# A change to a kernel

A Trainium2 kernel in raw Bass. Each change is traced through the code before it is run; then its result is given, and at the end why.

## The inputs

From the reference program:

~~~python
D_MODEL = 1024
BATCH = 1
SEQ = 512
DEPTH = 2
GRID_W = 64
NA_HEADS = 8
NA_HEAD_DIM = 64
NA_WIN_ROWS = 8
NA_WIN_COLS = 16
MLA_HEADS = 8
MLA_Q_RANK = 256
MLA_KV_RANK = 128
MLA_NOPE_DIM = 64
MLA_ROPE_DIM = 32
MLA_V_DIM = 64
ROPE_THETA = 10000.0
D_FF = 4 * D_MODEL
Q_BLOCK = 128
NORM_EPS = 1e-6
NA_WIDTH = NA_HEADS * NA_HEAD_DIM
MLA_WIDTH = MLA_HEADS * MLA_V_DIM
IN_SIZES = (NA_WIDTH, NA_WIDTH, NA_WIDTH, MLA_Q_RANK, MLA_KV_RANK, MLA_ROPE_DIM, 2 * D_MODEL)
IN_COLS = sum(IN_SIZES)
RPB_ROWS = 2 * NA_WIN_ROWS - 1
RPB_COLS = 2 * NA_WIN_COLS - 1
DEPTH_2 = 1
HEAD_DIM = 64
MIX_WIDTH = D_MODEL
GROUP_WIDTH = MIX_WIDTH // 4
CONV_WIDTH = 3
POOL_WINDOWS = (2, 4, 8, 16)
POOL_GROUP = GROUP_WIDTH // len(POOL_WINDOWS)
DSA_HEADS = GROUP_WIDTH // HEAD_DIM
IDX_HEADS = 8
IDX_DIM = 64
DSA_TOPK_MAX = 256
MOBA_HEADS = GROUP_WIDTH // HEAD_DIM
MOBA_BLOCK = 256
MOBA_TOPB_MAX = 3
REL_BUCKETS = 32
REL_MAX_DIST = 128
N_ATTN_HEADS = DSA_HEADS + MOBA_HEADS
def setup_inputs(seed=0):
    out = dict(first_inputs(seed))
    for name, value in second_inputs(seed + 1).items():
        if name != "x":
            out[name + "_2"] = value
    return out
def setup_inputs(seed=0):
    import zlib
    import numpy as np
    out = dict(_drawn_inputs(seed))
    spreads = {}
    factors = {'b_gate': 8.0,
     'rpb': 7.759,
     'g_q': 8.0,
     'g_kv': 3.471,
     'pool_scale_2': 3.005,
     'g_ple_2': 23.337}
    for name, (base, spread) in spreads.items():
        noise = np.random.default_rng([zlib.crc32(name.encode()), seed]).standard_normal(out[name].shape)
        drawn = base * np.exp(spread * noise) if base else spread * noise
        out[name] = __import__('jax').numpy.asarray(drawn.astype(out[name].dtype))
    for name, factor in factors.items():
        out[name] = (out[name] * factor).astype(out[name].dtype)
    return out
~~~

## The kernel

This version passes the check below. Parts that the changes do not touch are left out, as marked.

~~~python
from collections import Counter
from contextlib import ExitStack, contextmanager
import numpy as np
import concourse.bass as bass
from concourse import mybir
F32 = mybir.dt.float32
F32R = mybir.dt.float32r
I32 = mybir.dt.int32
ALU = mybir.AluOpType
ACT = mybir.ActivationFunctionType
AX = mybir.AxisListType
P = 128
D = 1024
S = 512
KT = D // P
TT = S // P
DEPTH = 2
CH = 2048
# ... lines 19 to 21 left out
ROWS, COLS = 8, 64
NAH = MLAH = 8
HD = 64
C_Q, C_K, C_V, C_CQ, C_CKV, C_UQ, C_UKV = 0, 2, 4, 6, 7, 8, 9
C_GNA, C_BNA, C_GMLA, C_BMLA, C_OUT, C_FF = 10, 14, 16, 20, 22, 26
FFJ = 4
C_LAYER = C_FF + 8 * FFJ
C2_IX, C2_Z, C2_V, C2_OUT, C2_GU, C2_DOWN, C2_PG, C2_PP, C2_END = 0, 3, 11, 13, 17, 39, 55, 59, 60
H2T = 22
N_CHUNK = DEPTH * C_LAYER + C2_END
ADA_PRO = 4
ADA_LAY = 4
V_GMIX, V_GMLP, V_BG, V_GQ, V_GKV, NV1 = 0, 8, 16, 32, 34, 35
W_GF, W_PRE, W_PS, W_CW, W_MPOST, W_FPRE, W_FPOST, W_PLE, NV2 = 0, 8, 16, 18, 24, 32, 40, 48, 56
M_SHA, M_SCA, M_GA, M_SHM, M_SCM, M_GM = (NV1 + 8 * i for i in range(6))
class View:
    def __init__(self, eng, made, per, entered):
        self.eng, self.made, self.per, self.entered = eng, made, per, entered
# ... lines 40 to 43 left out
        self.last = False
# ... lines 45 to 51 left out
    def next(self, name, k=1, unit=1):
        self.n[name] += k * unit
        return self.value(name, self.n[name])
    def count(self, name, k):
        return self.value(name, self.n[name] + k)
    def skip(self, name, k=1):
        self.n[name] += k
    def own(self, name):
        return self.value(name, self.p[name])
    def tick(self, name, unit=1):
        frame = 0 if self.l is None else 3 if self.last else 2 if self.j is not None else 1
        self.made[name][frame] += unit
        self.p[name] += unit
        return unit
    @contextmanager
    def layers(self):
        self.n, self.p = Counter(), Counter()
# ... lines 69 to 74 stand in the diff
    @contextmanager
    def ff(self):
        n0, p0 = Counter(self.n), Counter(self.p)
        self.eng.sem_inc(self.entered)
        with self.eng.Fori(0, FFJ) as j:
            self.j = j
            yield
        self.j = None
        self.n, self.p = n0, p0
        for name, (_, _, ff) in self.per.items():
# ... lines 85 to 91 stand in the diff
prod_ready p_in dve_chain fin_out sum_step ada2_used acc_ready vec2_ready half_used bias_step
""".split()
def build(nc, per, a, out):
    made = {n: [0, 0, 0, 0] for n in SIGNALS}
    with ExitStack() as ctx:
        def sem(name):
            return ctx.enter_context(nc.semaphore(name))
        x_in = sem("x_in")
        consts_in = sem("consts_in")
# ... lines 101 to 106 stand in the diff
        lin_out = sem("lin_out")
        sq_ready = sem("sq_ready")
        sq_used = sem("sq_used")
# ... lines 110 to 112 left out
        act_ready = sem("act_ready")
        x_ready = sem("x_ready")
# ... lines 115 to 144 left out
        sems = dict(osplit_ready=osplit_ready, act_ready=act_ready, o_copied=o_copied)
# ... lines 146 to 159 left out
        w_hi = sem("w_hi")
        w_split = sem("w_split")
        mlp_entered = sem("mlp_entered")
# ... lines 163 to 168 left out
        act_hi = fixed("act_hi", [KT, S], F32R)
        act_lo = fixed("act_lo", [KT, S], F32R)
        raw = fixed("raw", [2, CH])
        whi = fixed("whi", [2, CH], F32R)
        wlo = fixed("wlo", [2, CH], F32R)
        ident = fixed("ident", [P])
# ... lines 175 to 177 left out
        rstd = fixed("rstd", [S])
        ssum = fixed("ssum", [S])
        tmp = fixed("tmp", [2, S])
        cur = fixed("cur", [NV1 + 48])
        scl = fixed("scl", [2, KT])
        vec1 = fixed("vec1", [DEPTH, NV1])
        vec2 = fixed("vec2", [NV2])
# ... lines 185 to 192 left out
        iw = fixed("iw", [TT, 8])
        top8 = fixed("top8", [8])
        cosT = fixed("cosT", [S])
        sinT = fixed("sinT", [S])
# ... lines 197 to 199 left out
        def at(name, kb, shape, dt=F32):
            off = arena0 + int(kb * 1024)
            assert off + 4 * int(np.prod(shape)) <= arena_end, (name, kb, arena0, arena_end)
            return nc.alloc_sbuf_tensor_at(name, [P] + shape, dt, offset=off)
        ada = at("ada", 0, [KT, D])
        acc = at("acc", 62, [2, D])
        xin = at("xin", 32, [TT, D])
        cT = at("cT", 49, [KT])
        csig = at("csig", 49.5, [KT])
        posi = at("posi", 50, [S], I32)
# ... lines 210 to 215 stand in the diff
        KTn = at("KTn", 24, [4, S])
        Ve = at("Ve", 32, [TT, S])
        Vo = at("Vo", 40, [3, S])
# ... lines 219 to 229 left out
        craw = at("craw", 56, [3, S])
        cn_hi = at("cn_hi", 62, [3, S], F32R)
        cn_lo = at("cn_lo", 68, [3, S], F32R)
# ... lines 233 to 246 left out
        ik = at("ik", 40, [S])
        V2 = at("V2", 42, [TT, S])
        wide = at("wide", 50, [8, S])
        selm = at("selm", 66, [1152])
        ixr = at("ixr", 70.5, [2, S])
        p2_sb = at("p2_sb", 0, [4, S])
# ... lines 253 to 258 stand in the diff
        poolw = at("poolw", 86, [2, P])
        pcnt = at("pcnt", 74.5, [2, S])
# ... lines 261 to 271 left out
        ps = ctx.enter_context(nc.psum_tensor("ps", [P, 8, 512], F32))
        B_S, B_T, B_O, B_N = 2, 4, 6, 7
# ... lines 274 to 312 left out
        def _(sp):
            v = View(sp, made, per, mlp_entered)
            xv = a["x"].rearrange("o (r c) d -> (o c) r d", r=ROWS)
            for t in range(TT):
                sp.dma_start(xin[:, t, :], xv[16 * t:16 * t + 16]).then_inc(x_in, v.tick("x_in", 16))
            for dst, src in ((ident, "ident"), (ones, "ones"), (namask, "namask"), (vec1, "vec1"),
                             (vec2, "vec2"), (modf, "bada"), (cT, "cT"), (invf, "invf")):
                sp.dma_start(dst if dst is modf else dst[:], a[src]).then_inc(consts_in, v.tick("consts_in", 16))
            sp.dma_start(posi[:], a["positions"].broadcast_to((P, S))).then_inc(pos_in, v.tick("pos_in", 16))
            for k in range(KT):
                sp.dma_start(ada[:, k, :], a["w_ada"][k]).then_inc(ada_landed[k], 16)
            for k in range(2):
                sp.dma_start(raw[:, k, :], a["w_stream"][k]).then_inc(raw_landed[k], 16)
# ... lines 326 to 330 left out
            with sp.Fori(1, N_CHUNK // 2) as i:
                for k in range(2):
                    sp.wait_ge(w_split, 2 * i + (k - 1))
                    sp.dma_start(raw[:, k, :], a["w_stream"][bass.ds(2 * i + k, 1)]
# ... lines 335 to 345 stand in the diff
            sc = nc.scalar
            def split_hi(c):
# ... lines 348 to 357 left out
                sc.activation(whi[:, k, :], raw[:, k, :], ACT.Copy).then_inc(w_hi, 1)
            def evac(i, dst, func=ACT.Copy, rows=slice(0, P), cols=S, **kw):
                act.wait_ge(lin_full, v.next("lin_full"))
                sc.activation(dst, ps[rows, i % 2, 0:cols], func, **kw).then_inc(lin_out, v.tick("lin_out"))
                act.wait_ge(lin_out, v.own("lin_out"))
                v.skip("lin_out")
            def square(t, src):
                if t >= 2:
                    act.wait_ge(sum_step, v.next("sum_step"))
                sc.activation(sq[:, t % 2, :], src, ACT.Square).then_inc(sq_ready, v.tick("sq_ready"))
                if t == KT - 1:
                    act.wait_ge(sum_step, v.next("sum_step", 2))
            def norm(n_tiles, dim, src=None, hi=None, shift=None):
                for t in range(n_tiles if src else 0):
                    if t >= 2:
                        act.wait_ge(sq_used, v.next("sq_used"))
                    sc.activation(sq[:, t % 2, :], src(t), ACT.Square).then_inc(sq_ready, v.tick("sq_ready"))
                act.wait_ge(sq_used, v.next("sq_used", min(2, n_tiles) if src else 1))
                sc.activation(std[:], ps[:, B_N, :], ACT.Sqrt, bias=eps[:, 0:1],
                              scale=1.0 / dim).then_inc(std_ready, v.tick("std_ready"))
                act.wait_ge(std_ready, v.own("std_ready"))
                for t in range(n_tiles if hi else 0):
                    act.wait_ge(scaled_ready, v.next("scaled_ready"))
                    if shift is None:
                        ins = sc.activation(hi(t), tmp[:, t % 2, :], ACT.Copy)
                    else:
                        ins = sc.activation(hi(t), tmp[:, t % 2, :], ACT.Identity, bias=shift(t))
                    ins.then_inc(hi_ready, v.tick("hi_ready"))
# ... lines 386 to 389 left out
            def attend(units, p, pt, sb, n=0, ada0=None):
                for i in range(len(units) + 4):
                    if i < len(units):
# ... lines 393 to 395 left out
                        src = sb[:, i % 2, 0:w] if biased else ps[:, B_S + i % 2, 0:w]
                        sc.activation(p[:, i % 4, 0:w], src, ACT.Exp, bias=nmax[:, i % 4, :],
                                      scale=-1.0 if biased else 1.0,
                                      accum_out=rsum[:, i % 4, :]).then_inc(exp_done, v.tick("exp_done"))
                    u = i - 3
                    if 0 <= u < len(units):
                        w = units[u]["n"]
                        act.wait_ge(pt_full, v.count("pt_full", u + 1))
                        if u >= 2:
                            act.wait_ge(pv_done, v.count("pv_done", u - 1))
                        sc.activation(pt[:, u % 2, 0:w], ps[:, B_T + u % 2, 0:w],
                                      ACT.Copy).then_inc(pt_copied, v.tick("pt_copied"))
                    u = i - 4
                    if units is b2_units and u >= 0 and u % 8 == 7:
                        act.wait_ge(pv_done, v.count("pv_done", u + 1))
                        sc.activation(act_hi[:, (6, 7, 4, 5)[u // 8], :], ps[:, B_O, :],
                                      ACT.Copy).then_inc(o_hi, v.tick("o_hi"))
# ... lines 413 to 421 left out
                v.skip("max_ready", len(units))
                v.skip("pt_full", len(units))
                v.skip("pv_done", len(units))
                act.wait_ge(o_copied, v.next("o_copied", len(units) // 8))
# ... lines 426 to 440 stand in the diff
                     shift=lambda t: cur[:, M_SHA + t:M_SHA + t + 1])
                for h in range(2):
# ... lines 443 to 446 left out
                for c in range(C_Q, C_V):
                    for i in range(2):
                        evac(n, (QT if c < C_K else KTn)[:, 2 * (c % 2) + i, :],
                             scale=HD ** -0.5 if c < C_K else 1.0)
# ... lines 451 to 458 left out
                    act.dma_start(Vo[0:64, o, :], Ve[64:128, o, :]).then_inc(vodd_in, v.tick("vodd_in", 16))
                    act.dma_start(Vo[64:128, o, :], Ve[0:64, o + 1, :]).then_inc(vodd_in, v.tick("vodd_in", 16))
# ... lines 461 to 466 stand in the diff
                        evac(n, rraw[0:64, 2, :], rows=slice(0, 64))
# ... lines 468 to 474 stand in the diff
                    b = ps[:, n % 2, :]
                    sc.activation(qT[0:64, 2 * t, :], b[0:64, :], ACT.Copy, scale=96 ** -0.5)
                    sc.activation(qT[0:64, 2 * t + 1, :], b[64:128, :], ACT.Copy,
                                           scale=96 ** -0.5).then_inc(lin_out, v.tick("lin_out"))
# ... lines 479 to 486 left out
                for t in range(4):
                    act.wait_ge(lin_full, v.next("lin_full"))
                    b = ps[:, n % 2, :]
                    sc.activation(kT[0:64, 2 * t, :], b[0:64, :], ACT.Copy)
                    sc.activation(kT[0:64, 2 * t + 1, :], b[64:128, :], ACT.Copy).then_inc(lin_out, v.tick("lin_out"))
# ... lines 492 to 553 left out
            for dst, src in ((relT, "relT"), (onehot, "onehot"), (poolw, "poolw"), (pcnt, "pcnt"),
                             (caus, "caus")):
                d = dst[0:32] if dst is relT or dst is onehot else dst[:]
                act.dma_start(d, a[src]).then_inc(small2_in, v.tick("small2_in", 16))
            norm(KT, D)
            for t in range(KT):
                act.wait_ge(scaled_ready, v.next("scaled_ready"))
                sc.activation(x[:, t, :].rearrange("p (r c) -> p r c", r=ROWS),
                                       tmp[:, t % 2, :].rearrange("p (c r) -> p r c", r=ROWS),
                                       ACT.Copy).then_inc(permuted, v.tick("permuted"))
# ... lines 564 to 567 left out
            act.wait_ge(lin_full, v.next("lin_full"))
            sc.activation(relrow[0:8, P - 1:P - 1 + S], ps[0:8, 0, :], ACT.Copy).then_inc(lin_out, v.tick("lin_out"))
# ... lines 570 to 575 left out
            norm(KT, D, hi=lambda t: act_hi[:, t, :])
            n = 1
            for c in range(2):
                for i in range(2):
# ... lines 580 to 588 stand in the diff
                t = m // 8 + 1
                act.wait_ge(ix_full, v.next("ix_full"))
                if m >= 2:
# ... lines 592 to 594 left out
            for c in range(8):
                for i in range(2):
                    dst = zc[:, 2 * c + i, :] if c < 4 else zq[:, 2 * c - 8 + i, :]
# ... lines 598 to 603 stand in the diff
                n += 1
            for c in range(2):
                for t in range(TT):
                    evac(n, V2[:, t, 256 * c:256 * c + 256], cols=256)
# ... lines 608 to 611 left out
            for t in range(4):
                sc.activation(act_hi[:, t, :], zc[:, t if t < 2 else 4 + t, :],
                              ACT.Copy).then_inc(hi_ready, v.tick("hi_ready"))
            act.wait_ge(ix_used, v.next("ix_used", 2))
# ... lines 616 to 622 stand in the diff
                evac(n, mixr[:, t, :])
                n += 1
                if t % 2:
# ... lines 626 to 629 left out
            for c in range(H2T):
                act.wait_ge(lin_full, v.next("lin_full"))
                sc.activation(std[:], ps[:, n % 2, :], ACT.Sigmoid)
                sc.activation(sq[:, 0, :], ps[:, n % 2, :], ACT.Copy).then_inc(lin_out, v.tick("lin_out"))
# ... lines 634 to 639 left out
                sc.activation(h2_hi[:, c, :], tmp[:, c % 2, :], ACT.Copy).then_inc(hi_ready, v.tick("hi_ready"))
                act.wait_ge(hi_ready, v.own("hi_ready"))
            for t in range(KT):
                act.wait_ge(half_used, v.next("half_used"))
                split_hi(C2_DOWN + 2 * t + 2)
                act.wait_ge(lin_full, v.next("lin_full"))
# ... lines 646 to 678 left out
        def _(dve):
            v = View(dve, made, per, mlp_entered)
            ve = nc.vector
            def chain(ins):
                ins.then_inc(dve_chain, v.tick("dve_chain"))
                dve.wait_ge(dve_chain, v.own("dve_chain"))
# ... lines 685 to 687 left out
            def norm(n_tiles, src, scale, hi, lo, shift=None):
                dve.wait_ge(std_ready, v.next("std_ready"))
                chain(ve.reciprocal(rstd[:], std[:]))
                for t in range(n_tiles + 1):
                    if t < n_tiles:
                        ve.scalar_tensor_tensor(tmp[:, t % 2, :], src(t), scale(t), rstd[:],
                                                         ALU.mult, ALU.mult).then_inc(scaled_ready, v.tick("scaled_ready"))
                        dve.wait_ge(scaled_ready, v.own("scaled_ready"))
                    if t:
                        dve.wait_ge(hi_ready, v.next("hi_ready"))
                        h = hi(t - 1).bitcast(F32)
                        if shift is None:
                            ins = ve.tensor_tensor(lo(t - 1), tmp[:, (t - 1) % 2, :], h, ALU.subtract)
                        else:
                            ins = ve.scalar_tensor_tensor(lo(t - 1), tmp[:, (t - 1) % 2, :],
                                                          shift(t - 1), h, ALU.add, ALU.subtract)
                        ins.then_inc(act_ready, v.tick("act_ready"))
                        dve.wait_ge(act_ready, v.own("act_ready"))
            def add_square(t):
                dve.wait_ge(sq_ready, v.next("sq_ready"))
                if t == 0:
                    ins = ve.tensor_copy(ssum[:], sq[:, 0, :])
                else:
                    ins = ve.tensor_tensor(ssum[:], ssum[:], sq[:, t % 2, :], ALU.add)
                ins.then_inc(sum_step, v.tick("sum_step"))
                dve.wait_ge(sum_step, v.own("sum_step"))
# ... lines 714 to 729 stand in the diff
                sc = selm[:, s0:s0 + n]
                if m % 16 == 0:
                    chain(ve.tensor_tensor(sc[:, n - P:n], sc[:, n - P:n], caus[:], ALU.add))
                chain(ve.max(top8[:], sc))
# ... lines 734 to 746 left out
            def modulation(summed, h):
                k = h % KT
                dve.wait_ge(ada2_landed[h % 2], v.l * (8 * KT * ADA_LAY) + 16 * (h // 2 + 1))
                if k == 0:
                    if h % (2 * KT):
                        dve.wait_ge(lin_full, v.next("lin_full"))
# ... lines 753 to 760 left out
            def attend(units, p, sb, obuf, summed=None, h0=0):
                for i in range(len(units) + 4):
                    if i < len(units):
# ... lines 764 to 768 left out
                        src = ps[:, B_S + i % 2, 0:n]
                        if u["sel"] is not None:
                            chain(ve.tensor_tensor(sb[:, i % 2, 0:n], src, u["sel"], ALU.add))
                            src = sb[:, i % 2, 0:n]
# ... lines 773 to 783 left out
                    if 0 <= w < len(units):
                        n = units[w]["n"]
                        dve.wait_ge(exp_done, v.count("exp_done", w + 1))
                        chain(ve.reciprocal(rinv[:, w % 4, :], rsum[:, w % 4, :]))
                        ve.tensor_scalar(p[:, w % 4, 0:n], p[:, w % 4, 0:n], rinv[:, w % 4, :], None,
                                         ALU.mult).then_inc(p_ready, v.tick("p_ready"))
                    w = i - 4
                    if w >= 0 and w % 8 == 7:
                        dve.wait_ge(pv_done, v.count("pv_done", w + 1))
# ... lines 793 to 796 left out
                        else:
                            ve.tensor_copy(obuf[:, w // 8, :], ps[:, B_O, :]).then_inc(
# ... lines 799 to 802 left out
                v.skip("s_full", len(units))
                v.skip("exp_done", len(units))
                v.skip("pv_done", len(units))
            ve.memset(eps[:], EPS)
# ... lines 807 to 832 stand in the diff
                for m in range(2):
                    for k in range(KT):
# ... lines 835 to 846 left out
                ve.tensor_tensor(modf[:, bass.ds(16 * i, 16)], ps[:, B_N, 0:16],
                                 modf[:, bass.ds(16 * i, 16)], ALU.add).then_inc(ada_taken, 1)
            dve.wait_ge(ada_taken, ADA_PRO // 2)
            with v.layers():
# ... lines 851 to 855 left out
                ins.then_inc(vec_ready, v.tick("vec_ready"))
                dve.wait_ge(vec_ready, v.own("vec_ready"))
                dve.wait_ge(vec_ready, v.next("vec_ready"))
                norm(KT, lambda t: x[:, t, :], lambda t: scl[:, 0, t:t + 1],
                     lambda t: act_hi[:, t, :], lambda t: act_lo[:, t, :],
                     lambda t: cur[:, M_SHA + t:M_SHA + t + 1])
                dve.wait_ge(bias_in, v.next("bias_in", NAH, 16))
                v.skip("lin_out", 16)
# ... lines 864 to 880 stand in the diff
                    chain(ve.tensor_tensor(rmul[:, 1, :], rraw[:, 2 + w, :], sinT[:], ALU.mult))
                    for h in range(4):
# ... lines 883 to 897 left out
                ve.scalar_tensor_tensor(scl[:, 1, :], cur[:, M_SCM:M_SCM + 8], 1.0,
                                        cur[:, V_GMLP:V_GMLP + 8], ALU.add,
                                        ALU.mult).then_inc(vec2_ready, v.tick("vec2_ready"))
# ... lines 901 to 966 left out
            def convolution(t):
# ... lines 968 to 974 left out
                ve.tensor_tensor(zc[:, t, :], ct[:, 1, :], zc[:, 4 + t, :],
                                 ALU.mult).then_inc(ya_ready, v.tick("ya_ready"))
                dve.wait_ge(ya_ready, v.own("ya_ready"))
            def pooling(t):
                src, wins = zc[:, 6 + t, :], []
                for k in range(4 if t else 2):
# ... lines 981 to 983 left out
                    src = dst
                    wins.append(dst)
                for k, r in enumerate((slice(0, 64), slice(64, P))):
                    win = wins[2 * t + k]
                    chain(ve.tensor_tensor(win[r], win[r], pcnt[r, t, :], ALU.mult))
# ... lines 989 to 995 stand in the diff
                score = selm[:, s0:s0 + n]
                dve.wait_ge(ix_relu, v.next("ix_relu"))
                if h == 0:
                    ins = ve.tensor_scalar(score, ixr[:, m % 2, 0:n], iw[:, t, 0:1], None, ALU.mult)
                else:
                    ins = ve.scalar_tensor_tensor(score, ixr[:, m % 2, 0:n], iw[:, t, h:h + 1],
                                                  score, ALU.mult, ALU.add)
# ... lines 1003 to 1009 stand in the diff
                    pooling(m - 10)
                if m >= 8:
# ... lines 1012 to 1025 left out
            for c in range(H2T):
                dve.wait_ge(lin_out, v.next("lin_out", 2))
                chain(ve.tensor_tensor(tmp[:, c % 2, :], sq[:, 0, :], std[:], ALU.mult))
                ve.tensor_tensor(tmp[:, c % 2, :], tmp[:, c % 2, :], sq[:, 1, :], ALU.mult).then_inc(prod_ready, v.tick("prod_ready"))
# ... lines 1030 to 1043 left out
            for t in range(KT):
                dve.wait_ge(lin_out, v.next("lin_out"))
                chain(ve.tensor_tensor(pg[:, t, :], pg[:, t, :], ybuf[:, t % 2, :], ALU.mult))
                ve.tensor_tensor(x[:, t, :], x[:, t, :], pg[:, t, :], ALU.add).then_inc(x_ready, v.tick("x_ready"))
                dve.wait_ge(x_ready, v.own("x_ready"))
        @block.tensor
        def _(pe):
            v = View(pe, made, per, mlp_entered)
            te = nc.tensor
            def bank(n):
                if v.n["lin_out"] >= 1:
                    pe.wait_ge(lin_out, v.count("lin_out", -1))
                v.skip("lin_out")
                return ps[:, n % 2, :]
            def chunk(c):
                n = v.l * C_LAYER + (c + 1)
                if v.j is not None:
                    n = n + v.j * 8
                pe.wait_ge(w_split, n)
                return whi[:, c % 2, :], wlo[:, c % 2, :]
            def three(out, w, a, start, stop, swap=False):
                (wh, wl), (ah, al) = w, a
                if swap:
                    (wh, wl), (ah, al) = a, w
# ... lines 1068 to 1091 stand in the diff
                            pe.wait_ge(sems[wait], v.next(wait))
                        ins = part(b, i, k)
                    ins.then_inc(lin_full, v.tick("lin_full"))
                    if after:
                        after()
                return n + tiles
            def by_token(n, c, kts, cols, src, width, after=None):
                wh, wl = chunk(c)
                for t in range(TT):
# ... lines 1101 to 1107 left out
                    ins.then_inc(lin_full, v.tick("lin_full"))
# ... lines 1109 to 1111 left out
            def norm(n_tiles):
                for t in range(n_tiles):
                    pe.wait_ge(sq_ready, v.next("sq_ready"))
                    te.matmul(ps[:, B_N, :], ones[:], sq[:, t % 2, :], start=(t == 0),
                              stop=(t == n_tiles - 1)).then_inc(sq_used, v.tick("sq_used"))
# ... lines 1117 to 1164 left out
            for t in range(KT):
# ... lines 1166 to 1168 left out
                ins.then_inc(lin_full, v.tick("lin_full"))
# ... lines 1170 to 1179 left out
            with v.layers():
                norm_x(0)
                n = linear(0, C_Q, 2, KT, 256, h, wait="act_ready")
# ... lines 1183 to 1185 left out
                    n = by_token(n, c, KT, 256, h, 256)
                pe.wait_ge(lin_out, v.count("lin_out", 0))
                pe.wait_ge(vodd_in, v.next("vodd_in", 6, 16))
# ... lines 1189 to 1196 stand in the diff
                pe.wait_ge(act_ready, v.next("act_ready"))
                ckv = lambda k: (cn_hi[:, 2, :], cn_lo[:, 2, :])
                n = linear(n, C_UKV, 4, 1, 1024, ckv)
                n = by_token(n, C_UKV, 1, 1024, ckv, 512)
                pe.wait_ge(lin_out, v.count("lin_out", 0))
# ... lines 1202 to 1205 left out
                for br in range(2):
                    for c in range(4):
                        n = linear(n, (C_GNA, C_GMLA)[br] + c, 2, KT, 256, h)
                    for c in range(2):
                        n = linear(n, (C_BNA, C_BMLA)[br] + c, 4, 4, 512, os,
                                   wait="osplit_ready" if c == 0 else None)
                for c in range(4):
                    n = linear(n, C_OUT + c, 2, KT, 256, h, wait="act_ready" if c == 0 else None)
# ... lines 1214 to 1216 left out
                with v.ff():
                    n = linear(n, C_FF, 2, KT, 256, h, wait=normed)
                    for c in range(1, 4):
                        n = linear(n, C_FF + c, 2, KT, 256, h)
                    for c in range(4, 8):
                        n = linear(n, C_FF + c, 2, KT, 256, hid, wait="act_ready" if c == 4 else None)
            norm_x(0)
            pe.wait_ge(small2_in, v.next("small2_in", 5, 16))
            v.skip("lin_out")
            te.matmul(ps[0:8, 0, :], relT[0:32, :], onehot[0:32, 0:S], start=True, stop=True).then_inc(lin_full, v.tick("lin_full"))
            norm_x()
            n = 1
# ... lines 1229 to 1244 stand in the diff
                t, hh = m // 8 + 1, m % 8
                r = slice(64 * (hh % 2), 64 * (hh % 2) + 64)
                if m >= 2:
# ... lines 1248 to 1256 stand in the diff
                te.matmul(b, poolw[:, t, :], zc[:, 6 + t, :], start=True,
                          stop=True).then_inc(lin_full, v.tick("lin_full"))
                n += 1
            for c in range(2):
                n = by_token(n, C2_V + c, KT, 256, h, 256, after=index_product)
            pe.wait_ge(lin_out, v.count("lin_out", 0))
            pe.wait_ge(ix_relu, v.next("ix_relu", 2))
            attend(b2_units, p2_sb, pt2_sb)
            pe.wait_ge(act_ready, v.next("act_ready", 4))
# ... lines 1266 to 1269 left out
            for c in range(H2T):
                n = linear(n, C2_GU + c, 2, KT, 256, h, wait="act_ready" if c == 0 else None)
            for t in range(KT):
                b = bank(n)
                for half in range(2):
                    wh, wl = chunk(C2_DOWN + 2 * t + half)
                    for k in range(11):
                        kk_ = 11 * half + k
                        if t == 0:
                            pe.wait_ge(act_ready, v.next("act_ready"))
# ... lines 1280 to 1283 left out
                ins.then_inc(lin_full, v.tick("lin_full"))
# ... lines 1285 to 1288 left out
            for t in range(2):
                b = bank(n)
                for k in range(TT):
                    ins = te.transpose(b[:, P * k:P * k + P], pin[:, k, P * t:P * t + P], ident[:])
                ins.then_inc(lin_full, v.tick("lin_full"))
                n += 1
            for c in range(4):
# ... lines 1296 to 1302 stand in the diff
                    for f in range(4):
                        ins = te.transpose(b[:, P * f:P * f + P], x[:, 4 * k + f, P * t:P * t + P],
                                           ident[:])
                    ins.then_inc(lin_full, v.tick("lin_full"))
                    n += 1
    return made
def host_constants():
    p = np.arange(P)
    f32 = np.float32
    ident = np.eye(P, dtype=f32)
# ... lines 1313 to 1320 left out
    invf = np.empty((P, 2), f32)
# ... lines 1322 to 1334 left out
    return dict(ident=ident, ones=ones, namask=namask.reshape(P, 3, 256), invf=invf, onehot=onehot,
                pcnt=pcnt, caus=caus)
def chunks(w, cols):
    k, n = w.shape
    c = w.reshape(k // P, P, n // cols, cols).transpose(2, 1, 0, 3).reshape(n // cols, P, -1)
    return np.pad(c, ((0, 0), (0, 0), (0, CH - c.shape[2])))
def columns(v):
    return v.reshape(-1, P).T
def kernel(**inputs):
# ... lines 1344 to 1346 left out
    stream, vec1 = [], []
    for l in range(DEPTH):
# ... lines 1349 to 1364 left out
        for j in range(FFJ):
            stream += [chunks(i["w_ff1"][l][:, D * j:D * j + D], 256),
                       chunks(i["w_ff2"][l][D * j:D * j + D], 256)]
        vec1.append(np.concatenate([columns(i[k][l]) for k in ("g_mix", "g_mlp", "b_gate", "g_q", "g_kv")], 1))
    w = i["w_in_2"][0]
# ... lines 1370 to 1376 stand in the diff
    gu = i["w_gate_up_2"][0].reshape(D, 2, H2T, P).transpose(0, 2, 1, 3).reshape(D, -1)
    stream.append(chunks(gu, 256))
    down = chunks_down(i["w_down_2"][0])
    stream += [down, chunks(i["w_ple_gate_2"][0], 256), chunks(i["w_ple_proj_2"][0], 1024)]
    stream = np.concatenate(stream)
# ... lines 1382 to 1390 left out
    vec2 = np.concatenate([columns(v) for v in (
# ... lines 1392 to 1400 left out
    for final in (False, True):
        nc = bacc.Bacc("TRN2", target_bir_lowering=False, num_devices=1)
        aps = {k: nc.dram_tensor("in_" + k, v.shape, mybir.dt.from_np(v.dtype), kind="ExternalInput").ap()
               for k, v in arrays.items()}
        out = nc.dram_tensor("out", (1, S, D), F32, kind="ExternalOutput").ap()
        made = build(nc, counts, aps, out)
# ... lines 1407 to 1412 left out
~~~

## The check

Each version is built for the chip and then run in the instruction-level simulator with its race detector on. The run must end, and the outputs must be finite and agree with the reference within bounds. A version can fail by a data race, a semaphore race, a deadlock, NaN or inf, wrong values, a read of memory that it has not written, or a refusal by the build. The simulator fills memory that was never written with NaN and refuses most reads of bytes that still belong to an earlier tile. The race detector takes semaphore waits and drains, with what follows from them, as order. Queue order serves between TensorE's matmuls and transposes, except in the row-tile case below; on another engine it does not order a compute instruction's write after an earlier compute instruction's read, whatever the distance. It also counts as data races, when nothing orders them, two engines on one PSUM bank and 32-partition quadrant, reads included; two matmuls from different row tiles of one tiling mode into one bank and quadrant; and two Pool instructions in which different Q7 cores both read or both write the same 16 partitions, the cores being counted from each operand's start partition. A wait on an engine's compute instruction covers its earlier compute instructions. Most reads of SBUF or PSUM bytes last written under another tensor's name are refused, padding included.

## Change 1, to the kernel above

~~~diff
--- before.py
+++ after.py
@@ -69,6 +69,8 @@
         with self.eng.Fori(0, DEPTH) as l:
             self.l = l
             yield
+        self.enter_block2()
+    def enter_block2(self):
         self.n, self.p = Counter(), Counter()
         self.l = DEPTH
         self.last = True
@@ -85,7 +87,7 @@
             self.n[name] += FFJ * ff
             self.p[name] += FFJ * ff
 SIGNALS = """
-x_in consts_in pos_in c_sig ang_ready sin_done vec_ready lin_full lin_out sq_ready sq_used
+x_in consts_in pos_in c_sig ang_ready sin_done pool_step x_added add_ready vec_ready lin_full lin_out sq_ready sq_used
 std_ready scaled_ready hi_ready act_ready x_ready vodd_in bias_in s_full max_ready exp_done
 p_ready pt_full pt_copied pv_done o_copied permuted rope_done osplit_hi osplit_ready merged_ready
 square_ready small2_in rel_ready rel_out wide_in ix_full ix_relu ix_used ya_ready pool_d o_hi
@@ -101,6 +103,9 @@
         pos_in = sem("pos_in")
         c_sig = sem("c_sig")
         ang_ready = sem("ang_ready")
+        pool_step = sem("pool_step")
+        add_ready = sem("add_ready")
+        x_added = sem("x_added")
         sin_done = sem("sin_done")
         vec_ready = sem("vec_ready")
         lin_full = sem("lin_full")
@@ -210,6 +215,7 @@
         ang = at("ang", 52, [2, S])
         kk = at("kk", 56, [2, S])
         invf = at("invf", 60, [2])
+        prod = at("prod", 70, [2, S])
         o_na = at("o_na", 0, [4, S])
         o_mla = at("o_mla", 8, [4, S])
         QT = at("QT", 16, [4, S])
@@ -253,6 +259,7 @@
         pt2_sb = at("pt2_sb", 8, [2, S])
         s2_sb = at("s2_sb", 12, [2, S])
         relT = at("relT", 16, [8])
+        iwT = at("iwT", 76, [S])
         onehot = at("onehot", 17, [S])
         relrow = at("relrow", 20, [640])
         caus = at("caus", 85, [P])
@@ -335,11 +342,57 @@
                                  .rearrange("o p f -> (o p) f")).then_inc(raw_landed[k], 16)
         @block.gpsimd
         def _(pool):
-            with pool.Fori(0, N_CHUNK // 2) as i:
-                for k in range(2):
-                    pool.wait_ge(w_hi, 2 * i + (k + 1))
-                    nc.gpsimd.tensor_tensor(wlo[:, k, :], raw[:, k, :], whi[:, k, :].bitcast(F32),
-                                            ALU.subtract).then_inc(w_split, 1)
+            v = View(pool, made, per, mlp_entered)
+            gp = nc.gpsimd
+            def step(ins):
+                ins.then_inc(pool_step, v.tick("pool_step"))
+                pool.wait_ge(pool_step, v.own("pool_step"))
+            def split_lo(k, n):
+                pool.wait_ge(w_hi, n)
+                gp.tensor_tensor(wlo[:, k, :], raw[:, k, :], whi[:, k, :].bitcast(F32),
+                                 ALU.subtract).then_inc(w_split, 1)
+            def split_pairs(first, last):
+                with pool.Fori(first // 2, last // 2) as i:
+                    for k in range(2):
+                        split_lo(k, 2 * i + (k + 1))
+            def add_to_x():
+                for t in range(KT):
+                    pool.wait_ge(add_ready, v.next("add_ready"))
+                    gp.tensor_tensor(x[:, t, :], x[:, t, :], tmp[:, t % 2, :],
+                                     ALU.add).then_inc(x_added, v.tick("x_added"))
+            pool.wait_ge(pos_in, v.next("pos_in", 1, 16))
+            pool.wait_ge(consts_in, v.next("consts_in", 8, 16))
+            step(gp.tensor_copy(kk[:, 0, :].rearrange("p (c r) -> p c r", r=ROWS),
+                                posi[:].rearrange("p (r c) -> p c r", r=ROWS)))
+            step(gp.tensor_scalar(ang[:, 0, :], kk[:, 0, :], invf[:, 0:1], None, ALU.mult))
+            big = 12582912.0
+            step(gp.tensor_scalar(kk[:, 0, :], ang[:, 0, :], 0.5 / np.pi, 0.0, ALU.mult, ALU.add))
+            step(gp.tensor_scalar(kk[:, 1, :], ang[:, 0, :], 0.5 / np.pi, 0.25, ALU.mult, ALU.add))
+            step(gp.tensor_scalar(kk[:], kk[:], big, None, ALU.add))
+            step(gp.tensor_scalar(kk[:], kk[:], big, None, ALU.subtract))
+            c1 = 6.28125
+            c2 = float(np.float32(np.round((2 * np.pi - c1) * 2 ** 20) / 2 ** 20))
+            c3 = float(2 * np.pi - c1 - c2)
+            step(gp.tensor_copy(ang[:, 1, :], ang[:, 0, :]))
+            for c in (c1, c2, c3):
+                step(gp.tensor_scalar(prod[:], kk[:], c, None, ALU.mult))
+                step(gp.tensor_tensor(ang[:], ang[:], prod[:], ALU.subtract))
+            step(gp.tensor_scalar(ang[:, 1, :], ang[:, 1, :], float(np.pi / 2), None, ALU.add))
+            step(gp.tensor_scalar(ang[:], ang[:], -3.1415925, 3.1415925, ALU.max, ALU.min))
+            gp.tensor_scalar(ang[:, 0, :], ang[:, 0, :], invf[:, 1:2], None,
+                             ALU.mult).then_inc(ang_ready, v.tick("ang_ready"))
+            v.enter_block2()
+            first = DEPTH * C_LAYER
+            mixed, fed = first + C2_GU + 2, first + C2_PG + 2
+            split_pairs(0, mixed - 1)
+            split_lo(0, mixed)
+            add_to_x()
+            split_lo(1, mixed + 1)
+            split_pairs(mixed + 1, fed - 1)
+            split_lo(0, fed)
+            add_to_x()
+            for c in range(fed, N_CHUNK):
+                split_lo(c % 2, c + 1)
         @block.scalar
         def _(act):
             v = View(act, made, per, mlp_entered)
@@ -426,15 +479,15 @@
             act.wait_ge(consts_in, v.next("consts_in", 8, 16))
             sc.activation(csig[:], cT[:], ACT.Sigmoid).then_inc(c_sig, v.tick("c_sig"))
             act.wait_ge(c_sig, v.own("c_sig"))
-            act.wait_ge(ang_ready, v.next("ang_ready"))
-            sc.activation(sinT[:], ang[:, 0, :], ACT.Sin)
-            sc.activation(cosT[:], ang[:, 1, :], ACT.Sin).then_inc(sin_done, v.tick("sin_done"))
-            act.wait_ge(sin_done, v.own("sin_done"))
             for t in range(KT):
                 evac(t, x[:, t, :])
                 square(t, x[:, t, :])
             for c in range(2):
                 split_hi(c)
+            act.wait_ge(ang_ready, v.next("ang_ready"))
+            sc.activation(sinT[:], ang[:, 0, :], ACT.Sin)
+            sc.activation(cosT[:], ang[:, 1, :], ACT.Sin).then_inc(sin_done, v.tick("sin_done"))
+            act.wait_ge(sin_done, v.own("sin_done"))
             with v.layers():
                 act.wait_ge(vec_ready, v.next("vec_ready"))
                 norm(KT, D, hi=lambda t: act_hi[:, t, :],
@@ -461,6 +514,8 @@
                 attend(na_units, p_sb, pt_sb, s_sb, n, 0)
                 n += 2
                 for i in range(4):
+                    if i == 2:
+                        norm(2, 256, src=lambda t: craw[:, t, :], hi=lambda t: cn_hi[:, t, :])
                     if i < 3:
                         evac(n, craw[:, i, :])
                     else:
@@ -468,7 +523,6 @@
                     n += 1
                     if i % 2:
                         split_hi(C_CQ + i // 2 + 2)
-                norm(2, 256, src=lambda t: craw[:, t, :], hi=lambda t: cn_hi[:, t, :])
                 norm(1, 128, src=lambda t: craw[:, 2, :], hi=lambda t: cn_hi[:, 2, :])
                 for t in range(4):
                     act.wait_ge(lin_full, v.next("lin_full"))
@@ -580,9 +634,14 @@
                     evac(n, iq[:, 2 * c + i, :])
                     n += 1
                 split_hi(c + 2)
-            evac(n, ik[:])
-            n += 1
-            evac(n, iw[:].rearrange("p t h -> p (t h)"), cols=32, scale=8 ** -0.5 * 64 ** -0.5)
+            act.wait_ge(lin_full, v.next("lin_full"))
+            b = ps[:, n % 2, :]
+            sc.activation(ik[0:64, :], b[0:64, :], ACT.Copy)
+            sc.activation(ik[64:P, :], b[0:64, :], ACT.Copy)
+            sc.activation(iwT[0:8, :], b[64:72, :], ACT.Copy,
+                          scale=8 ** -0.5 * 64 ** -0.5).then_inc(lin_out, v.tick("lin_out"))
+            act.wait_ge(lin_out, v.own("lin_out"))
+            v.skip("lin_out")
             n += 1
             split_hi(C2_Z + 1)
             def index_relu(m):
@@ -598,6 +657,9 @@
                     evac(n, dst, scale=HD ** -0.5 if c in (4, 6) else 1.0)
                     n += 1
                     index_relu(2 * c + i)
+                if c == 0:
+                    evac(n, iw[:].rearrange("p t h -> p (t h)"), cols=32)
+                    n += 1
                 split_hi(C2_Z + c + 2)
             for t in range(2):
                 evac(n, zc[:, 6 + t, :], scale=vec2[:, W_PS + t:W_PS + t + 1])
@@ -616,7 +678,7 @@
             attend(b2_units, p2_sb, pt2_sb, s2_sb)
             def added():
                 for t in range(KT):
-                    act.wait_ge(x_ready, v.next("x_ready"))
+                    act.wait_ge(x_added, v.next("x_added"))
                     square(t, x[:, t, :])
                 norm(KT, D, hi=lambda t: act_hi[:, t, :])
             for t in range(KT):
@@ -714,16 +776,17 @@
             def norm_add(src, w0):
                 dve.wait_ge(std_ready, v.next("std_ready"))
                 chain(ve.reciprocal(rstd[:], std[:]))
-                for t in range(KT):
-                    chain(ve.scalar_tensor_tensor(tmp[:, t % 2, :], src[:, t, :],
-                                                  vec2[:, w0 + t:w0 + t + 1], rstd[:],
-                                                  ALU.mult, ALU.mult))
-                    ve.tensor_tensor(x[:, t, :], x[:, t, :], tmp[:, t % 2, :],
-                                     ALU.add).then_inc(x_ready, v.tick("x_ready"))
-                    dve.wait_ge(x_ready, v.own("x_ready"))
-                    if t:
-                        add_square(t - 1)
-                add_square(KT - 1)
+                for t in range(KT + 3):
+                    if t < KT:
+                        if t >= 2:
+                            dve.wait_ge(x_added, v.next("x_added"))
+                        ve.scalar_tensor_tensor(tmp[:, t % 2, :], src[:, t, :],
+                                                vec2[:, w0 + t:w0 + t + 1], rstd[:],
+                                                ALU.mult, ALU.mult).then_inc(add_ready, v.tick("add_ready"))
+                        dve.wait_ge(add_ready, v.own("add_ready"))
+                    if t >= 3:
+                        add_square(t - 3)
+                dve.wait_ge(x_added, v.next("x_added", 2))
             def topk_round(m):
                 t = m // 16 + 1
                 s0, n = (0, 256, 640)[t - 1], P * (t + 1)
@@ -807,26 +870,6 @@
             dve.wait_ge(c_sig, v.next("c_sig"))
             ve.tensor_tensor(cact[:], cT[:], csig[:], ALU.mult).then_inc(cact_ready, 1)
             dve.wait_ge(cact_ready, 1)
-            dve.wait_ge(pos_in, v.next("pos_in", 1, 16))
-            dve.wait_ge(consts_in, v.next("consts_in", 8, 16))
-            chain(ve.tensor_copy(kk[:, 0, :].rearrange("p (c r) -> p c r", r=ROWS),
-                                 posi[:].rearrange("p (r c) -> p c r", r=ROWS)))
-            chain(ve.tensor_scalar(ang[:, 0, :], kk[:, 0, :], invf[:, 0:1], None, ALU.mult))
-            big = 12582912.0
-            chain(ve.tensor_scalar(kk[:, 0, :], ang[:, 0, :], 0.5 / np.pi, 0.0, ALU.mult, ALU.add))
-            chain(ve.tensor_scalar(kk[:, 1, :], ang[:, 0, :], 0.5 / np.pi, 0.25, ALU.mult, ALU.add))
-            chain(ve.tensor_scalar(kk[:], kk[:], big, None, ALU.add))
-            chain(ve.tensor_scalar(kk[:], kk[:], big, None, ALU.subtract))
-            c1 = 6.28125
-            c2 = float(np.float32(np.round((2 * np.pi - c1) * 2 ** 20) / 2 ** 20))
-            c3 = float(2 * np.pi - c1 - c2)
-            chain(ve.tensor_copy(ang[:, 1, :], ang[:, 0, :]))
-            for c in (c1, c2, c3):
-                chain(ve.scalar_tensor_tensor(ang[:], kk[:], -c, ang[:], ALU.mult, ALU.add))
-            chain(ve.tensor_scalar(ang[:, 1, :], ang[:, 1, :], float(np.pi / 2), None, ALU.add))
-            chain(ve.tensor_scalar(ang[:], ang[:], -3.1415925, 3.1415925, ALU.max, ALU.min))
-            ve.tensor_scalar(ang[:, 0, :], ang[:, 0, :], invf[:, 1:2], None, ALU.mult).then_inc(ang_ready, v.tick("ang_ready"))
-            dve.wait_ge(ang_ready, v.own("ang_ready"))
             for t in range(KT):
                 add_square(t)
             with dve.Fori(0, ADA_PRO // 2) as i:
@@ -864,17 +907,19 @@
                 v.skip("lin_full", 16)
                 attend(na_units, p_sb, s_sb, o_na, acc_na, 0)
                 v.skip("lin_out", 2)
-                dve.wait_ge(lin_out, v.next("lin_out", 4))
+                dve.wait_ge(lin_out, v.next("lin_out", 2))
+                norm(2, lambda t: craw[:, t, :], lambda t: cur[:, V_GQ + t:V_GQ + t + 1],
+                     lambda t: cn_hi[:, t, :], lambda t: cn_lo[:, t, :])
+                dve.wait_ge(lin_out, v.next("lin_out", 2))
+                norm(1, lambda t: craw[:, 2 + t, :], lambda t: cur[:, V_GKV:V_GKV + 1],
+                     lambda t: cn_hi[:, 2 + t, :], lambda t: cn_lo[:, 2 + t, :])
+                v.skip("sq_ready", 3)
                 ve.tensor_tensor(rmul[0:32, 0, :], rraw[0:32, 2, :], cosT[0:32, :], ALU.mult)
                 chain(ve.tensor_tensor(rmul[0:32, 1, :], rraw[32:64, 2, :], sinT[32:64, :], ALU.mult))
                 for h in range(MLAH):
                     ins = ve.tensor_tensor(kT[64:96, h, :], rmul[0:32, 0, :], rmul[0:32, 1, :], ALU.add)
                 ins.then_inc(rope_done, v.tick("rope_done"))
                 dve.wait_ge(rope_done, v.own("rope_done"))
-                for t0, k, c in ((0, 2, V_GQ), (2, 1, V_GKV)):
-                    norm(k, lambda t: craw[:, t0 + t, :], lambda t: cur[:, c + t:c + t + 1],
-                         lambda t: cn_hi[:, t0 + t, :], lambda t: cn_lo[:, t0 + t, :])
-                v.skip("sq_ready", 3)
                 dve.wait_ge(lin_out, v.next("lin_out", 8))
                 for w in range(2):
                     ve.tensor_tensor(rmul[:, 0, :], rraw[:, w, :], cosT[:], ALU.mult)
@@ -989,7 +1034,7 @@
                     ins = ve.tensor_tensor(zc[r, 6 + t, :], win[r], zc[r, 6 + t, :], ALU.subtract)
                 ins.then_inc(pool_d, v.tick("pool_d"))
                 dve.wait_ge(pool_d, v.own("pool_d"))
-            dve.wait_ge(lin_out, v.next("lin_out", 6))
+            dve.wait_ge(lin_out, v.next("lin_out", 8))
             for m in range(24):
                 t, h = m // 8 + 1, m % 8
                 s0, n = (0, 256, 640)[t - 1], P * (t + 1)
@@ -1003,7 +1048,7 @@
                 ins.then_inc(ix_used, v.tick("ix_used"))
                 dve.wait_ge(ix_used, v.own("ix_used"))
                 if m == 7:
-                    dve.wait_ge(lin_out, v.next("lin_out", 8))
+                    dve.wait_ge(lin_out, v.next("lin_out", 6))
                 if m in (8, 9):
                     convolution(m - 8)
                 elif m in (10, 11):
@@ -1068,24 +1113,31 @@
                 te.matmul(out, wh, ah, start=start, stop=False)
                 te.matmul(out, wh, al, start=False, stop=False)
                 return te.matmul(out, wl, ah, start=False, stop=stop)
-            def linear(n, c, tiles, kts, cols, src, wait=None, after=None):
+            def linear(n, c, tiles, kts, cols, src, wait=None, after=None, between=None):
                 wh, wl = chunk(c)
                 def part(b, i, k):
                     o = k * cols + P * i
                     return three(b, (wh[:, o:o + P], wl[:, o:o + P]), src(k), k == 0, k == kts - 1)
                 if wait is not None and tiles == 2:
-                    b = [bank(n), bank(n + 1)]
-                    for k in range(kts):
-                        if isinstance(wait, list):
-                            pe.wait_ge(act_ready, wait[k])
-                        else:
-                            pe.wait_ge(sems[wait], v.next(wait))
+                    b, lag = [bank(n)], 2
+                    for k in range(kts + lag):
+                        if k == lag:
+                            b.append(bank(n + 1))
                         for i in range(2):
-                            ins = part(b[i], i, k)
-                            if k == kts - 1:
+                            kt = k - lag * i
+                            if not 0 <= kt < kts:
+                                continue
+                            if i == 0 and isinstance(wait, list):
+                                pe.wait_ge(act_ready, wait[kt])
+                            elif i == 0:
+                                pe.wait_ge(sems[wait], v.next(wait))
+                            ins = part(b[i], i, kt)
+                            if kt == kts - 1:
                                 ins.then_inc(lin_full, v.tick("lin_full"))
                     return n + tiles
                 for i in range(tiles):
+                    if i and between:
+                        between()
                     b = bank(n + i)
                     for k in range(kts):
                         if i == 0 and wait is not None:
@@ -1189,8 +1241,7 @@
                 attend(na_units, p_sb, pt_sb, n, acc_na)
                 n += 2
                 n = linear(n, C_CQ, 2, KT, 256, h)
-                n = linear(n, C_CKV, 2, KT, 256, h)
-                norm(2)
+                n = linear(n, C_CKV, 2, KT, 256, h, between=lambda: norm(2))
                 norm(1)
                 cn = lambda k: (cn_hi[:, k, :], cn_lo[:, k, :])
                 n = linear(n, C_UQ, 8, 2, 1024, cn, wait="act_ready")
@@ -1229,16 +1280,6 @@
             for c in range(2):
                 n = linear(n, C2_IX + c, 2, KT, 256, h, wait="act_ready" if c == 0 else None)
             n = linear(n, C2_IX + 2, 1, KT, 256, h)
-            wh, wl = chunk(C2_IX + 2)
-            b = bank(n)
-            for t in range(TT):
-                for k in range(KT):
-                    o = 256 * k + P
-                    ins = three(b[:, 8 * t:8 * t + 8], (wh[:, o:o + 8], wl[:, o:o + 8]),
-                                (act_hi[:, k, P * t:P * t + P], act_lo[:, k, P * t:P * t + P]),
-                                k == 0, k == KT - 1, swap=True)
-            ins.then_inc(lin_full, v.tick("lin_full"))
-            n += 1
             index = iter(range(24))
             def index_product():
                 m = next(index)
@@ -1248,9 +1289,16 @@
                     pe.wait_ge(ix_relu, v.next("ix_relu"))
                 te.matmul(ps[:, B_S + m % 2, 0:P * (t + 1)], iq[r, hh // 2, P * t:P * t + P],
                           ik[r, 0:P * (t + 1)], start=True, stop=True).then_inc(ix_full, v.tick("ix_full"))
-            pe.wait_ge(lin_out, v.count("lin_out", -1))
+            pe.wait_ge(lin_out, v.count("lin_out", 0))
             for c in range(8):
                 n = linear(n, C2_Z + c, 2, KT, 256, h, after=index_product)
+                if c == 0:
+                    b = bank(n)
+                    for t in range(TT):
+                        ins = te.transpose(b[:, 8 * t:8 * t + 8], iwT[0:8, P * t:P * t + P],
+                                           ident[0:8, 0:8])
+                    ins.then_inc(lin_full, v.tick("lin_full"))
+                    n += 1
             pe.wait_ge(pool_d, v.next("pool_d", 2))
             for t in range(2):
                 b = bank(n)
@@ -1296,7 +1344,7 @@
                 n = linear(n, C2_PG + c, 2, KT, 256, h, wait="act_ready" if c == 0 else None)
             n = linear(n, C2_PP, KT, 2, 1024, lambda k: (pT_hi[:, k, :], pT_lo[:, k, :]),
                        wait="act_ready")
-            pe.wait_ge(x_ready, v.next("x_ready", 3 * KT))
+            pe.wait_ge(x_ready, v.next("x_ready", KT))
             for t in range(TT):
                 for k in range(2):
                     b = bank(n)
@@ -1370,7 +1418,7 @@
     o = np.cumsum([0] + [256] * 7 + [512, 64, 8, 256, 256, 256])
     part = lambda k: w[:, o[k]:o[k + 1]]
     stream.append(chunks(part(7), 256))
-    stream.append(chunks(np.concatenate([part(8), part(8), part(9), np.zeros((D, 120), w.dtype)], 1), 256))
+    stream.append(chunks(np.concatenate([part(8), part(9), np.zeros((D, 184), w.dtype)], 1), 256))
     for k in (0, 1, 2, 3, 4, 5, 10, 11):
         stream.append(chunks(part(k), 256))
     stream += [chunks(part(6), 256), chunks(part(12), 256), chunks(i["w_out_2"][0], 256)]
~~~

### Trace

1. The hunks in order.
 - `View`: `enter_block2` is split out of `layers`.
 - `SIGNALS` and semaphores gain `pool_step`, `add_ready`, `x_added`.
 - Arena: `prod` at 70 KiB, `[2, S]`; `iwT` at 76 KiB, `[S]`.
 - gpsimd: angles move here; `split_pairs`, `split_lo` and two `add_to_x` calls replace the single loop.
 - scalar prologue: the sines move after the `x` evacuations.
 - scalar and vector, layer: the two-tile norm of `craw` moves between the evacuations of `craw` tiles 1 and 2.
 - scalar, block 2: `ik` is written in two halves and `iwT[0:8]` added; `iw` is evacuated after chunk `C2_Z`.
 - `added` waits for `x_added`; `norm_add` on vector leaves the add to gpsimd.
 - vector waits on `lin_out` become 8 and 6; the angle block and its `consts_in` wait go.
 - tensor: `linear` gets a lag of 2 and `between`; token-wise index weights become four transposes; the final `x_ready` count is `KT`.
 - host: the `C2_IX + 2` chunk packs part 8 (64 columns), part 9 (8), zeros (184).

2. Chunk order on gpsimd. `C_LAYER` = 26 + 32 = 58, `first` = 116, `mixed` = 116 + 17 + 2 = 135, `fed` = 116 + 55 + 2 = 173, `N_CHUNK` = 176. `split_pairs(0, 134)` covers chunks 0..133. `split_lo(0, 135)` is chunk 134, which is even. `split_lo(1, 136)` is chunk 135. `split_pairs(136, 172)` covers 136..171, `split_lo(0, 173)` is chunk 172, and the last loop covers 173..175 with slots 1, 0, 1. Is each hi part available before an add starts? Chunk 134 is `C2_GU + 1`; projection chunks end at `C2_OUT + 3` = 16, so splitting two ahead reaches 18. Chunk 172 is `C2_PG + 1` = 56, two ahead of `C2_DOWN + 15`. The next split is not needed before the add. This closes.

3. `norm_add`. At t = 0, 1 vector writes `tmp[0]`, `tmp[1]` without a wait on the add. At t = 2 it waits for one `x_added`, which covers the gpsimd read of `tmp[0]`. At t = 7 it has waited six times; `dve.wait_ge(x_added, v.next("x_added", 2))` makes eight. Squares 0..7 are added at t = 3..10. Can scalar `square(2)` hang? It needs the sum step of tile 0, made at vector t = 3, which needs only two adds. Tile t's square needs tile t-2's sum, made at t + 1 after t adds. This closes. The sum over `x_ready` falls from 3 * 8 to 8 as two calls stop producing it, and the change to `KT` matches.

4. Removed vector waits. The vector block no longer waits for `consts_in`. It does wait for `c_sig`, and scalar increments that after `act.wait_ge(consts_in, v.next("consts_in", 8, 16))`. `cT`, `modf` and the vectors therefore stay ordered through that wait. `sinT` and `cosT` are written before scalar enters the layers, and vector reads them after layer `lin_out` counts.

5. Angle arithmetic on gpsimd. Every angle instruction but the last goes through `step`, which waits on its own completion; the Trainium skill's GPSIMD page asks for that where cores could differ. All operands are SBUF. `prod` fills 70..74 KiB, `acc` ends at 62 + 8 = 70, `kk` ends at 60 and `invf` sits at 60. `ang - prod` replaces the `scalar_tensor_tensor` form; c1 = 6.28125 and small multiples keep the rounding small. What occupies the unseen buffers of this phase cannot be checked.

6. Layer norm order. Tensor runs CQ tiles 0 and 1, then CKV tile 0, then `norm(2)`, then tile 1. Scalar evacuates `craw` 0 and 1, then squares. CKV tile 0 needs the bank of two tiles before, already evacuated, so no cycle arises. Bank `B_N` is rewritten by `norm(1)` only after the third `sq_ready`, which scalar issues after its `Sqrt`. Vector waits split 2 + 2, equal to the old 4. This closes.

7. `linear` with lag. k = 0, 1 do tile 0 only; k = 2 opens the second bank and does tile 1, kt = 0; k = 9 ends with tile 1, kt = 7. Waits are taken once per kt at i = 0, always before tile 1 reads that kt. Tile 0 signals `lin_full` first. This closes.

8. Index counts. `lin_out`: four `iq`, one `ik`/`iwT`, two Z tiles and one `iw` give 8, the new wait. Before m = 8 the total is 8 + 6 = 14, as 6 + 8 was before, so Z tiles 0..7 are done. Scalar runs `index_relu(0)` and `(1)` before evacuating `iw`; only m >= 2 waits for `ix_used`, so vector's wait for 8 can be met. The transposes read `iwT[0:8]` with `ident[0:8, 0:8]`; `bank(n)` at that point has waited for the `ik` tile. The scale moves to the `iwT` write.

9. Is 76 KiB free for `iwT`? `iwT` is `[S]` F32 = 2,048 bytes: 76..78 KiB. Neighbours: `selm` 66 + 4.5 = 70.5; `ixr` 70.5..74.5; `pcnt = at("pcnt", 74.5, [2, S])` is 2 * 512 * 4 = 4,096 bytes: 74.5..78.5 KiB. The two overlap on all 2,048 bytes of `iwT`: `pcnt[:, 0, 384:512]` at 76..76.5 and `pcnt[:, 1, 0:384]` at 76.5..78. `at` asserts only the arena end, so the build does not object.

10. Are both live together? `pcnt` is loaded by `act.dma_start(d, a[src])` in the `small2_in` loop, before `norm(KT, D)` of block 2, on all 128 partitions. Tensor waits for all five loads before its `relT` matmul, and scalar waits for that matmul, so the load precedes the `iwT` write. `sc.activation(iwT[0:8, :], b[64:72, :], ...)` then replaces those bytes in partitions 0..7. After that, at m = 10 and 11, `pooling` executes `win[r], win[r], pcnt[r, t, :]` with `r` = `slice(0, 64)` first. For t = 0 this reads columns 384..511 of partitions 0..7, last written as `iwT`. The printed lines hold no reload of `pcnt`.

11. Could this show as a race first? The scalar write carries a `lin_out` increment, and vector waits for 8 and later 14 before pooling. The tensor reads of `iwT` occur before the `iw` evacuation counted in that 8. The accesses are ordered, so the fault is the stale name: the read is refused. Were it allowed, the pooling divisors for eight channels would be index weights.

12. Weighing. The gpsimd adds are the riskiest of the synchronisation changes and close with the final two-count wait. The `iwT`/`pcnt` overlap occurs on every schedule. The forecast is a refused read of `pcnt` in the first `pooling` call, holding another tensor's bytes; wrong values would be second.

Verdict before the run: it reads memory that it has not written, or goes out of bounds (chance of passing: 3 in 100).

### Result

The version read memory that it had not written, or went out of bounds.

~~~text
RuntimeError: Attempt to read data for sbuf tensor pcnt_136 (id: 93) accessed memory that's potentially conflicting with
  - iwT_131 (line 208, 
~~~

## Trying a fix

Steps 9 and 10 found this: pcnt_136 is the tensor read, iwT_131 the writer that holds 76 to 78 KiB inside pcnt's 74.5 to 78.5. The repair needs 2 KiB outside the arena, idle from the norm to m = 0; tmp's first half is that.

~~~diff
--- before.py
+++ after.py
@@ -260,5 +260,4 @@
         s2_sb = at("s2_sb", 12, [2, S])
         relT = at("relT", 16, [8])
-        iwT = at("iwT", 76, [S])
         onehot = at("onehot", 17, [S])
         relrow = at("relrow", 20, [640])
@@ -639,5 +638,5 @@
             sc.activation(ik[0:64, :], b[0:64, :], ACT.Copy)
             sc.activation(ik[64:P, :], b[0:64, :], ACT.Copy)
-            sc.activation(iwT[0:8, :], b[64:72, :], ACT.Copy,
+            sc.activation(tmp[0:8, 0, :], b[64:72, :], ACT.Copy,
                           scale=8 ** -0.5 * 64 ** -0.5).then_inc(lin_out, v.tick("lin_out"))
             act.wait_ge(lin_out, v.own("lin_out"))
@@ -1296,5 +1295,5 @@
                     b = bank(n)
                     for t in range(TT):
-                        ins = te.transpose(b[:, 8 * t:8 * t + 8], iwT[0:8, P * t:P * t + P],
+                        ins = te.transpose(b[:, 8 * t:8 * t + 8], tmp[0:8, 0, P * t:P * t + P],
                                            ident[0:8, 0:8])
                     ins.then_inc(lin_full, v.tick("lin_full"))
~~~

No second name touches pcnt. Tensor waits for every act_ready before the lin_full that precedes the scalar write, so vector has finished with tmp. Vector's wait for 8 includes the iw evacuation, which follows the transposes. No count changes and 2 KiB of arena is freed. The risks are a left-out use of tmp before that wait, and a race or wrong value in the gpsimd adds that the refusal hid. Chance of passing: 82 in 100.

The patched version passed the check.

The run confirms that moving the index weights into `tmp` clears the refused read, and no second fault showed; the patched version was not run on a chip. The patch cures the fault and gives up no part of the change. "2 KiB of arena is freed" is false: `pcnt` still holds those bytes. Nor does the repair need bytes outside the arena: any 2 KiB that is idle over that span, and whose earlier contents are not read after it, would serve. That `tmp` is idle there, and that no second name touches `pcnt`, rests partly on left-out lines.

## Why change 1 failed

The deciding rule, in the check's text, refuses most reads of SBUF or PSUM bytes last written under another tensor's name. Before the change, index weights went from PSUM straight to `iw`, and no printed line wrote the `pcnt` bytes between their load and `pooling`. By the code's ordering a chip would be harmed too: scaled index weights would replace pooling factors in those bytes. No run measured the size of the output error.

The trace in hindsight. The forecast was right, and steps 9 and 10 decided it: the byte sum and the order of load, overwrite and read hold when recounted. Step 11 is false in "the pooling divisors for eight channels": `pooling(1)` also reads `pcnt[0:64, 1, :]`, whose columns 0 to 383 overlap, so sixteen channels are hit, eight per tile. Its word "divisors" is also wrong: `pooling` applies `pcnt` with `ALU.mult`, so these are factors. Step 3 is false in "made at t + 1 after t adds" for t = 7: vector step 8 issues no further wait, so six adds have been awaited, not seven; its conclusion stands. Step 5 left unseen buffers open. The patched version keeps `prod`, the gpsimd adds, the lagged `linear` and the new counts, so the simulator does not object to them there; the chip remains unsettled.

To carry over. When a change adds a tensor at a fixed arena offset, compute its byte range against every neighbour's full extent, and for each overlap check whether either tensor is read after the other has written the shared bytes and before its own next write of them.
